# A change to a kernel

A Trainium2 kernel in Tile. Each change is traced through the code before it is run; then its result is given, and at the end why.

## The inputs

From the reference program:

~~~python
D_MODEL = 1024
BATCH = 1
SEQ = 256
DEPTH = 1
PLE_DIM = 256
EPS = 1e-6
GLA_HEADS = 4
GLA_DK = 64
GLA_DV = 128
GLA_LOWRANK = 16
GLA_TAU = 16.0
GLA_CHUNK = 64
DIFF_HEADS = 4
DIFF_DH = 64
DIFF_DV = 2 * DIFF_DH
ROPE_THETA = 500000.0
ROPE_DIM = DIFF_DH // 4
Q_BLOCK = 128
N_GROUPS = 4
EXPERTS_PER_GROUP = 8
N_EXPERTS = N_GROUPS * EXPERTS_PER_GROUP
TOP_K = 2
D_EXPERT = 256
SPLIT_SIZES = (
    GLA_HEADS * GLA_DK,
    GLA_HEADS * GLA_DK,
    GLA_HEADS * GLA_DV,
    GLA_HEADS * GLA_DV,
    GLA_LOWRANK,
    DIFF_HEADS * 2 * DIFF_DH,
    DIFF_HEADS * 2 * DIFF_DH,
    DIFF_HEADS * DIFF_DV,
    D_MODEL,
    D_MODEL,
)
D_IN = sum(SPLIT_SIZES)
kernel_name = "hybrid_gla_diffattn_hmoe_block"
~~~

The reference program's inputs, by name, type and shape:

~~~text
x: float32 [1, 256, 1024]
p: float32 [1, 1, 256, 256]
positions: int32 [1, 256]
attn_norm: float32 [1, 1024]
w_in: float32 [1, 1024, 5136]
w_a2: float32 [1, 16, 256]
b_a: float32 [1, 256]
gla_norm: float32 [1, 128]
lambda_q1: float32 [1, 64]
lambda_k1: float32 [1, 64]
lambda_q2: float32 [1, 64]
lambda_k2: float32 [1, 64]
diff_subln: float32 [1, 128]
w_branch_a: float32 [1, 512, 1024]
w_branch_b: float32 [1, 512, 1024]
w_out: float32 [1, 1024, 1024]
ffn_norm: float32 [1, 1024]
w_router_group: float32 [1, 1024, 4]
b_router_group: float32 [1, 4]
w_router_expert: float32 [1, 1024, 32]
b_router_expert: float32 [1, 32]
w_gate: float32 [1, 32, 1024, 256]
w_up: float32 [1, 32, 1024, 256]
w_down: float32 [1, 32, 256, 1024]
w_ple: float32 [1, 256, 1024]
ple_norm: float32 [1, 1024]
w_ple_gate: float32 [1, 1024, 1024]
final_norm: float32 [1024]
~~~

## The kernel

This version passes the check below. Parts that the changes do not touch are left out, as marked.

~~~python
from contextlib import ExitStack
import numpy as np
import concourse.bass as bass
import concourse.tile as tile
from concourse import mybir
from concourse.masks import make_identity
from concourse._compat import with_exitstack
F32 = mybir.dt.float32
F32R = mybir.dt.float32r
BF16 = mybir.dt.bfloat16
I32 = mybir.dt.int32
U32 = mybir.dt.uint32
AF = mybir.ActivationFunctionType
ALU = mybir.AluOpType
AX = mybir.AxisListType
PSUM = bass.MemoryType.PSUM
P = 128
T = 256
NT = T // P
D = 1024
KC = D // P
EPS = 1e-6
LAMBDA_INIT = 0.2
NEG = -3.0e38
NE = 32
CAP = 32
NQ = NE // 4
FE = 256
NSLOT = 22
NFREE = NSLOT - 12
ROWS = 8
EVERY = 3
W1, W2 = 4, 3
SG = 54
LG0, LG1, LG2 = 1, 1, 1
LATE = 2
WARM = 1, 2, 2, 2
LAG = 7
DUM1, DUM2, DUM3 = 5, 3, 0
C_GQK, C_GV, C_GR, C_AL = 0, 512, 1024, 1536
C_DQ, C_DK, C_DV, C_GA, C_GB = 1552, 2064, 2576, 3088, 4112
class Ordered:
    def __init__(self, tc, engine):
        self.tc, self.engine, self.on = tc, engine, True
    def __getattr__(self, name):
        def call(*args, **kwargs):
            ins = getattr(self.engine, name)(*args, **kwargs)
            return self.tc.keep_in_program_order(ins) if self.on else ins
        return call
@with_exitstack
# ... lines 51 to 56 left out
):
# ... lines 58 to 61 left out
    cst = ctx.enter_context(tc.tile_pool(name="cst", bufs=1))
    slots = ctx.enter_context(tc.tile_pool(name="slots", bufs=1))
    psa = ctx.enter_context(tc.tile_pool(name="psa", bufs=4, space=PSUM))
    psb = ctx.enter_context(tc.tile_pool(name="psb", bufs=4, space=PSUM))
    stage, ext = ExitStack(), []
    wst = stage.enter_context(tc.tile_pool(name="wst", bufs=3))
    def slot(k, shape, dtype, name):
        return (ext[0] if k == NSLOT else slots).tile([P] + shape, dtype, tag=f"S{k}", name=name)
    def by_rows(a):
        return a.rearrange("q (p r) -> q p r", r=ROWS)
    def by_runs(t, n):
        return xh[:, t, :].rearrange("q (r p) -> q p r", r=ROWS)[:, n * 64:(n + 1) * 64, :]
    def acc_bank(name):
        return psa.tile([P, 512], F32, tag="pa", name=name)
    def bank(name):
        return psb.tile([P, 512], F32, tag="pb", name=name)
    V, A, E, Y, Q = (Ordered(tc, e) for e in (nc.vector, nc.scalar, nc.tensor, nc.sync, nc.gpsimd))
    def col(t, a):
        return a[:, t:t + 1]
    xh = cst.tile([P, NT, D], F32, name="xh")
    xn = slot(NSLOT - 1, [NT, D], F32, "xn")
    tmp = slot(9, [2048], F32, "tmp")
    early = slot(6, [2048], F32, "early")
    xsq, g_attn, invf = early[:, 0:D], early[:, 1024:1032], early[:, 1032:1040]
    ang, rnd, tmpa = [early[:, 1080 + 16 * i:1096 + 16 * i].rearrange("p (t j) -> p t j", t=NT) for i in range(3)]
    posT, lsum = early[:, 1072:1074], early[:, 1074:1076]
    av, vecs = tmp[0:KC, 1664:1792], tmp[0:10, 1536:1664]
    posi, posf = tmp[0:NT, 1280:1408].bitcast(I32), tmp[0:NT, 1408:1536]
    wa2, alT = tmp[:, 1024:1280], tmp[:, 1792:2048]
    babc = tmp[:, 0:256]
    lams = tmp[:, 256:512].rearrange("p (i n) -> p i n", i=4)
    rts = tmp[:, 512:1024].rearrange("p (i h n) -> p i h n", i=4, h=16)
    def load_x(t, n):
        Y.dma_start(xn[:, t, n * 512:(n + 1) * 512], xs[t * P:(t + 1) * P, n * 512:(n + 1) * 512])
    load_x(0, 0)
    Y.dma_start(av, attn_norm[0].rearrange("(k p) -> k p", p=P))
    load_x(1, 0)
    Q.dma_start(posi, positions[0].rearrange("(t p) -> t p", p=P))
    wr = cst.tile([P, KC, 40], F32, name="wr")
    brt = cst.tile([P, 40], F32, name="brt")
    warm = cst.tile([P, 1], F32, name="warm")
    V.memset(warm, 0.0)
    A.activation(warm, warm, AF.Sin)
    V.memset(early[:, 0:512], 1.0)
    pw = bank("warm")
    for _ in range(2):
        E.matmul(pw[:, 0:432], early[:, 0:P], early[:, 0:432], start=True, stop=True)
    ident = cst.tile([P, P], F32, name="ident")
    make_identity(nc, ident)
    halfpi = cst.tile([P, 1], F32, name="halfpi")
    Q.memset(halfpi, float(np.float32(np.pi / 2)))
    for j in range(8):
        Q.memset(invf[:, j:j + 1], float(np.float32(500000.0 ** (-j / 8.0))))
    msk = slot(10, [4, P], F32, "msk")
    tri, tru, gmask = msk[:, 0, :], msk[:, 1, :], msk[:, 2:4, :]
    Q.memset(tri, 1.0 / 16.0)
    Q.affine_select(tri, tri, pattern=[[1, P]], compare_op=ALU.is_ge, fill=0.0, base=0, channel_multiplier=-1)
    Q.memset(tri[0:64, 64:128], 0.0)
    Q.memset(tru, 1.0 / 16.0)
    Q.affine_select(tru, tru, pattern=[[-1, P]], compare_op=ALU.is_gt, fill=0.0, base=0, channel_multiplier=1)
    Q.memset(tru[64:128, 0:64], 0.0)
    ind = cst.tile([P, 2], F32, name="ind")
    Q.memset(ind, 0.0)
    Q.memset(ind[0:64, 0:1], 1.0 / 16.0)
    Q.memset(ind[64:128, 1:2], 1.0 / 16.0)
    Q.memset(gmask, 1.0)
    Q.affine_select(gmask, gmask, pattern=[[0, 2], [1, P]], compare_op=ALU.is_ge, fill=0.0, base=0, channel_multiplier=-1)
    Q.memset(gmask[0:64, :, 64:128], 0.0)
    cmask = cst.tile([P, P], F32, name="cmask")
    Q.memset(cmask, 0.0)
    Q.affine_select(cmask, cmask, pattern=[[-1, P]], compare_op=ALU.is_ge, fill=NEG, base=0, channel_multiplier=1)
# ... lines 133 to 135 left out
    iota = cst.tile([P, NE], F32, name="iota")
    Q.iota(iota, pattern=[[1, NE]], base=0, channel_multiplier=0, allow_small_or_imprecise_dtypes=True)
    def rsqrt_steps(y, ss, scale):
        n = y.shape[-1]
        v = cst.tile([P, 8], F32, tag="rs_v", name="rs_v", bufs=2)[:, 0:n]
        a = cst.tile([P, 8], F32, tag="rs_a", name="rs_a", bufs=2)[:, 0:n]
# ... lines 142 to 146 left out
        for _ in range(3):
            yield 1
            if n == 1:
                V.scalar_tensor_tensor(a, y, v, y, ALU.mult, ALU.mult)
            else:
                V.tensor_tensor(a, y, y, ALU.mult)
                V.tensor_tensor(a, a, v, ALU.mult)
            V.scalar_tensor_tensor(y, a, 1.5, y, ALU.add, ALU.mult)
    def rsqrt(ss, n, scale, name):
        y = cst.tile([P, n], F32, tag=f"rs_{name}", name=f"{name}_y")
        for _ in rsqrt_steps(y, ss, scale):
            pass
        return y
    ring = list(range(11, NSLOT - 2)) + [NSLOT - 1, 2, 5, 3, 6, 8, 7, 4, 9, 10, NSLOT - 2, 1, 0, NSLOT]
    ring2 = ring[:15] + ring[19:-1]
    tiles = []
# ... lines 163 to 168 left out
    def slot_of(i):
        return ring[i] if i < len(ring) else ring2[(i - len(ring)) % len(ring2)]
    halves = []
    def refill(n=1, whole=True):
        for _ in range(n):
            i = next(order, None)
            if i is None:
                break
            wt = slot(slot_of(i), [4, 512], F32, f"wt{i}")
            flat = wt.rearrange("p a b -> p (a b)").rearrange("p (k n) -> p k n", k=2)
            kind, q, j = tiles[i]
            if kind == "gu":
                dst = wt.rearrange("p a b -> p (a b)").rearrange("p (r f) -> p r f", r=ROWS)
                wtiles[tiles[i]] = dst
                src = (w_gate, w_up)[j // 4][4 * q + j % 4].rearrange("(p r) f -> p r f", r=ROWS)
                halves.extend([(dst, src)] if whole else [(dst[:, r:r + 4], src[:, r:r + 4]) for r in (0, 4)])
            elif kind == "dq":
                dst = wt.rearrange("p a b -> p (a b)").rearrange("p (e n) -> p e n", e=8)
                wtiles[tiles[i]] = dst
                src = w_down[4 * q:4 * q + 4, :, j * 256:(j + 1) * 256].rearrange("e (k p) n -> p (e k) n", p=P)
                halves.extend((dst[:, 4 * e:4 * e + 4, :], src[:, 4 * e:4 * e + 4, :]) for e in range(2))
            else:
                wtiles[tiles[i]] = flat
                src = w_down[4 * q + j].rearrange("(p k) n -> p k n", p=P) if kind == "d" else \
                    w_ple_gate[j * 256:(j + 1) * 256, :].rearrange("(k p) n -> p k n", p=P)
                halves.extend([(flat, src)] if whole and kind == "d" else [(flat[:, k, :], src[:, k, :]) for k in range(2)])
        while whole and halves:
            Y.dma_start(*halves.pop(0))
    def split(hi, lo, src, gain):
        if gain is None:
            return (A.activation(hi, src, AF.Copy),
                    V.tensor_tensor(lo, src, hi.bitcast(F32), ALU.subtract))
        return (A.activation(hi, src, AF.Copy, scale=gain),
                V.scalar_tensor_tensor(lo, src, gain, hi.bitcast(F32), ALU.mult, ALU.subtract))
    xT = [slot(i, [KC, T], F32R, f"xT{i}") for i in range(2)]
    sinT = cst.tile([P, NT, 8], F32, name="sinT")
    cosT = cst.tile([P, NT, 8], F32, name="cosT")
    def wait(n):
        for _ in range(n):
            yield 1
    def small_loads():
        yield from wait(6)
        for dst, src in ((g_exp, ffn_norm[0].rearrange("(p r) -> p r", r=ROWS)), (babc, b_a.to_broadcast([P, 256])), (vecs[0:8, :], ffn_norm[0].rearrange("(k p) -> k p", p=P)), (vecs[8:9, :], gla_norm), (vecs[9:10, :], diff_subln),
                         *((lams[:, j, :], l.to_broadcast([P, 64])) for j, l in enumerate((lambda_q1, lambda_k1, lambda_q2, lambda_k2)))):
            yield 1
            Y.dma_start(dst, src)
    def rope_steps():
        yield from wait(W1)
        V.tensor_copy(posf, posi)
        yield 1
        pp = bank("pp")
        E.transpose(pp[:, 0:2], posf, ident[0:NT, 0:NT])
        V.tensor_copy(posT, pp[:, 0:2])
        for t in range(NT):
            Q.tensor_scalar(ang[:, t, :], invf, posT[:, t:t + 1], None, ALU.mult)
        MAGIC = 12582912.0
        Q.tensor_scalar(rnd, ang, float(np.float32(1.0 / (2 * np.pi))), MAGIC, ALU.mult, ALU.add)
        Q.tensor_scalar(rnd, rnd, MAGIC, None, ALU.subtract)
        c1 = 201.0 / 32.0
        c2 = 253.0 / 131072.0
        c3 = float(np.float32(2 * np.pi - c1 - c2))
        for c in (c1, c2, c3):
            Q.tensor_scalar(tmpa, rnd, -c, None, ALU.mult)
            Q.tensor_tensor(ang, ang, tmpa, ALU.add)
        Q.tensor_scalar(ang, ang, 3.1415925, -3.1415925, ALU.min, ALU.max)
        yield from wait(W2)
        A.activation(sinT, ang, AF.Sin)
        A.activation(ang, ang, AF.Abs)
        A.activation(cosT, ang, AF.Sin, scale=-1.0, bias=halfpi)
        yield 1
    pv = bank("pv")
    E.transpose(pv[:, 0:8], av, ident[0:8, 0:8])
    V.tensor_copy(g_attn, pv[:, 0:8])
    xps = {}
    def x_transposed(q):
        for t in range(NT):
            xps[q, t] = bank(f"pxT{t}{q}")
            for j in range(4):
                E.transpose(xps[q, t][:, j * P:(j + 1) * P], xn[:, t, (4 * q + j) * P:(4 * q + j + 1) * P], ident)
    def x_parts(k, ts=range(NT)):
        q, j = k // 4, k % 4
        if (q, 0) not in xps:
            x_transposed(q)
        for t in ts:
            split(xT[0][:, k, t * P:(t + 1) * P], xT[1][:, k, t * P:(t + 1) * P], xps[q, t][:, j * P:(j + 1) * P], g_attn[:, k:k + 1])
    scr = cst.tile([P, P], BF16, name="scr")
    ssx = cst.tile([P, NT], F32, name="ssx")
    rstd = []
    ready = []
    def until(what):
        while what not in ready:
            yield 1
    def x_norm():
        yield from wait(4)
        for t in range(NT):
            yield 1
            A.activation(xsq, xn[:, t, :], AF.Square, accum_out=ssx[:, t:t + 1])
        rstd.append(cst.tile([P, NT], F32, name="rstd"))
        yield 1
        yield from rsqrt_steps(rstd[0], ssx, 1.0 / D)
        yield 1
        A.activation(gqk[0], gqk_acc[0], AF.Copy, scale=col(0, rstd[0]))
        V.tensor_scalar(gqk[1], gqk_acc[1], col(1, rstd[0]), None, ALU.mult)
        ready.append("rstd")
    units, raws, parts, fill = [], {}, {}, list(range(NFREE))
    back, side = lanes = [[], []]
    more = slot(NSLOT - 2, [4, 512], F32, "more_r")
    def raw_load(i):
        if i < len(units) and i not in raws and i not in parts and i >= state["i"]:
            src, kc, n, name = units[i][0]
            raws[i] = wst.tile([P, kc, n], F32, tag="w_raw", name=f"{name}_r", bufs=4) if (i + 2) // 4 % 2 else \
                more[:, (i + 2) % 4, :].rearrange("p (k n) -> p k n", k=kc)
            Y.dma_start(raws[i], src.rearrange("(k p) n -> p k n", p=P))
    def part(i):
        if i < len(units) and i not in parts:
            src, kc, n, name = units[i][0]
            if i == 0:
                x_parts(0, [0])
            elif i < KC:
                x_parts(i)
            if units[i][3]:
                tag, bufs = ("w_raw",) * 2 if i == state.get("last") else ("w_h", "w_l"), 4 if i == state.get("last") else None
                parts[i] = [wst.tile([P, kc, n], F32R, tag=tag[c], name=f"{name}_{'hl'[c]}", bufs=bufs) for c in range(2)]
                split(parts[i][0], parts[i][1], raws.pop(i), None)
            else:
                parts[i] = raws.pop(i)
            if i == 0:
                x_parts(0, [1])
    def step(n=1, lane=0):
        for _ in range(n):
            gens = lanes[lane]
            while gens:
                try:
                    waits[lane] = next(gens[0]) or 2
                    break
                except StopIteration:
                    gens.pop(0)
    def both(*gens):
        gens = list(gens)
        while gens:
            for g in list(gens):
                try:
                    next(g)
                except StopIteration:
                    gens.remove(g)
            yield 1
    def run(upto):
        while state["i"] < upto:
            i = state["i"]
            for a in range(8):
                raw_load(i + a)
                if a < 3:
                    part(i + a)
            units[i][1](parts.pop(i))
            state["i"] = i + 1
            part(i + 3)
            raw_load(i + 8)
            if units[i][2]:
                units[i][2]()
            for lane in range(2):
                waits[lane] -= 1
                if waits[lane] <= 0:
                    waits[lane] = 2
                    step(lane=lane)
            if KC <= i < state.get("quiet", i + 1) and i % EVERY == EVERY - 1:
                if fill and not halves:
                    fill.pop()
                    refill(whole=False)
                if halves:
                    Y.dma_start(*halves.pop(0))
    state = {"i": 0}
    waits = [2, 2]
    def mm3(acc, a, b, first, last):
        E.matmul(acc, a[0], b[0], start=first, stop=False)
        E.matmul(acc, a[1], b[0], start=False, stop=False)
        E.matmul(acc, a[0], b[1], start=False, stop=last)
    def stream(aT, nk, w, c0, name, done, mk=acc_bank):
        acc = []
        def emit(k):
            def f(ws):
                if k == 0:
                    acc.extend(mk(f"{name}_{t}") for t in range(NT))
                for t in range(NT):
                    mm3(acc[t], [a[:, k, t * P:(t + 1) * P] for a in aT], [w_[:, 0, :] for w_ in ws], k == 0, k == nk - 1)
            return f
        for k in range(nk):
            units.append(((w[k * P:(k + 1) * P, c0:c0 + 512], 1, 512, f"{name}_{k}"), emit(k),
                          (lambda: done(acc)) if k == nk - 1 else None, True))
    def proj(c0, dst, name, then=None):
        def done(acc):
            for t in range(NT):
                A.activation(dst[t], acc[t], AF.Copy, scale=col(t, rstd[0]))
            if then is not None:
                back.append(then())
        stream(xT, KC, w_in, c0, name, done)
    gq = slot(2, [4, 512], F32, "gq")
    gqk, gv = [gq[:, t, :] for t in range(NT)], [gq[:, 2 + t, :] for t in range(NT)]
    glc = slot(5, [2048], F32, "glc")
    xl = glc[:, 0:512].rearrange("p (t n) -> p t n", t=NT)
    la = glc[:, 512:1024].rearrange("p (t n) -> p t n", t=NT)
    eb = glc[:, 1024:1792].rearrange("p (i n) -> p i n", i=3)
    ke = glc[:, 1792:2048]
    gqk_acc = []
    stream(xT, KC, w_in, C_GQK, "gqk", gqk_acc.extend)
    for i in range(2):
        raw_load(i)
    for t in range(NT):
        load_x(t, 1)
    def x_copied():
        for n in range(2):
            for t in range(NT):
                yield 2
                cs = slice(n * 512, (n + 1) * 512)
                A.activation(by_runs(t, n), by_rows(xn[:, t, cs]), AF.Copy)
    gains = cst.tile([P, 10], F32, name="gains")
    g_ffn, g_gla = gains[:, 0:8], gains[:, 8:9]
    g_exp = cst.tile([P, KC], F32, name="g_exp")
    g_diff = cst.tile([P, 1], F32, name="g_diff")
    nlam = cst.tile([P, 1], F32, name="nlam")
    def small_steps():
        pv = bank("pv2")
        E.transpose(pv[:, 0:10], vecs, ident[0:10, 0:10])
        V.tensor_copy(gains, pv[:, 0:10])
        V.tensor_scalar(g_diff, gains[:, 9:10], 1.0 - LAMBDA_INIT, None, ALU.mult)
        V.tensor_tensor(lams[:, 0::2, :], lams[:, 0::2, :], lams[:, 1::2, :], ALU.mult)
        V.tensor_reduce(lsum, lams[:, 0::2, :], AX.X, ALU.add)
        yield 1
        A.activation(lsum, lsum, AF.Exp)
        V.tensor_tensor(nlam, lsum[:, 1:2], lsum[:, 0:1], ALU.subtract)
        V.tensor_scalar(nlam, nlam, LAMBDA_INIT, None, ALU.subtract)
        yield 1
# ... lines 400 to 402 left out
    def forget(k0):
        def f(ws):
            if k0 == 0:
                pal.append(bank("pal"))
            for c in range(2):
                for k in range(4):
                    E.matmul(pal[0][32 * k:32 * k + 32, 0:T], ws[:, k, 0:32], xT[c][:, k0 + k, :].bitcast(F32),
                             start=k0 == c == 0, stop=k0 > 0 and c == 1)
            if k0:
                V.tensor_copy(alT, pal[0][:, 0:T])
        return f
    def log_gate():
        yield from until("rstd")
        for t in range(NT):
            pl = bank(f"pl{t}")
            E.matmul(pl[:, 0:256], alT[:, t * P:(t + 1) * P], wa2, start=True, stop=True)
            V.scalar_tensor_tensor(xl[:, t, :], pl[:, 0:256], col(t, rstd[0]), babc, ALU.mult, ALU.add)
        V.scalar_tensor_tensor(la, xl, -1.0, xl, ALU.mult, ALU.max)
        A.add_instruction(mybir.InstLoadActFuncSet(name=nc.get_next_instruction_name(), act_func_set_id=6))
        yield LG0
        A.activation(la, la, AF.Exp, scale=-1.0)
        yield LG1
        A.activation(la, la, AF.Ln, bias=1.0)
        yield LG2
        V.scalar_tensor_tensor(la, xl, 0.0, la, ALU.min, ALU.subtract)
        ready.append("la")
    for k0 in range(0, KC, 4):
        units.append(((w_in[k0 * P:(k0 + 4) * P, C_AL:C_AL + P], 4, P, f"w_al{k0}"), forget(k0),
                      (lambda: side.extend([log_gate(), x_copied()])) if k0 else None, False))
    gla = slot(3, [2048], F32, "gla")
    sts = gla[:, 0:1536].rearrange("p (i h j v) -> p i h j v", i=3, h=2, j=2)
    qd = gla[:, 1536:2048].rearrange("p (i n) -> p i n", i=2)
    glb = slot(4, [4, 4, P], F32, "glb")
    osl = slot(6, [4, 4, P], F32, "osl")
    oa, ob = [osl[:, t] for t in range(NT)], [osl[:, 2 + t] for t in range(NT)]
    decT = cst.tile([P, 2, 2 * NT], F32, name="decT")
    states = [None]
    Q.memset(gla[:, 0:1536], 0.0)
    Q.memset(glb[:, 0:2], 0.0)
    attT, qdT = [glb[:, t] for t in range(NT)], []
    ssa = cst.tile([P, NT, 4], F32, name="ssa")
    def gla_steps():
        yield from until("la")
        for t in range(NT):
            pb = bank(f"pb{t}")
            E.matmul(pb[:, 0:256], tri, la[:, t, :], start=True, stop=True)
            E.matmul(pb[:, 256:512], tru, la[:, t, :], start=True, stop=True)
            pd = bank(f"pd{t}")
            for hp in range(2):
                E.matmul(pd[:, 2 * hp:2 * hp + 2], la[:, t, hp * P:(hp + 1) * P], ind, start=True, stop=True)
            A.activation(decT[:, :, 2 * t:2 * t + 2], pd[:, 0:4].rearrange("p (h c) -> p h c", h=2), AF.Exp)
            A.activation(eb[:, 0, :], pb[:, 0:256], AF.Exp)
            A.activation(eb[:, 1, :], pb[:, 0:256], AF.Exp, scale=-1.0)
            A.activation(eb[:, 2, :], pb[:, 256:512], AF.Exp)
            V.scalar_tensor_tensor(qd[:, 0, :], gqk[t][:, 0:256], 0.125, eb[:, 0, :], ALU.mult, ALU.mult)
            V.tensor_tensor(qd[:, 1, :], gqk[t][:, 256:512], eb[:, 1, :], ALU.mult)
            Q.tensor_tensor(ke, gqk[t][:, 256:512], eb[:, 2, :], ALU.mult)
            yield
            pq = bank(f"pq{t}")
            for i in range(2):
                for hp in range(2):
                    E.transpose(pq[:, (2 * i + hp) * P:(2 * i + hp + 1) * P], qd[:, i, hp * P:(hp + 1) * P], ident)
            qkT = glb[:, 2 + t].rearrange("p (a b) c -> p a b c", a=2)
            V.tensor_copy(glb[:, 2 + t], pq.rearrange("p (a c) -> p a c", a=4))
            qdT.append(qkT)
            yield
            pas = [bank(f"pa{t}{j}") for j in range(2)]
            for hp in range(2):
                for j in range(2):
                    r = slice(64 * j, 64 * j + 64)
                    E.matmul(pas[j][:, hp * P:(hp + 1) * P], qkT[r, 1, hp, :], qkT[r, 0, hp, :], start=True, stop=True)
            for j in range(2):
                V.copy_predicated(attT[t][:, j::2, :], gmask.bitcast(I32), pas[j][:, 0:256].rearrange("p (h c) -> p h c", h=2))
            yield 1
            for c in range(2 if t < NT - 1 else 1):
                rc = slice(64 * c, 64 * c + 64)
                pu = bank(f"pu{t}{c}")
                for h in range(4):
                    E.matmul(pu[64 * (h % 2):64 * (h % 2) + 64, (h // 2) * P:(h // 2 + 1) * P],
                                     ke[rc, h * 64:(h + 1) * 64], gv[t][rc, h * P:(h + 1) * P], start=True, stop=True)
                st = sts[:, 2 * t + c]
                for j in range(2):
                    r = slice(64 * j, 64 * j + 64)
                    for hp in range(2):
                        src = pu[r, hp * P:(hp + 1) * P]
                        if states[-1] is None:
                            V.tensor_copy(st[r, hp, j, :], src)
                        else:
                            V.scalar_tensor_tensor(st[r, hp, j, :], states[-1][r, hp, j, :],
                                                           decT[r, hp, 2 * t + c:2 * t + c + 1], src, ALU.mult, ALU.add)
                states.append(st)
            yield
        for t in range(NT):
            po = bank(f"po{t}")
            cs = [c for c in range(2) if states[2 * t + c] is not None]
            def intra(h, c=None):
                r = slice(0, P) if c is None else slice(64 * c, 64 * c + 64)
                E.matmul(po[r, h * P:(h + 1) * P], attT[t][:, h, r], gv[t][:, h * P:(h + 1) * P], start=h == 0,
                                 stop=h == 3 and c not in cs)
            for h in range(3):
                intra(h)
            for c in range(2):
                intra(3, c)
            for c in cs:
                for hp in range(2):
                    E.matmul(po[64 * c:64 * c + 64, hp * 256:(hp + 1) * 256], qdT[t][:, 0, hp, 64 * c:64 * c + 64],
                                     states[2 * t + c][:, hp].rearrange("p j v -> p (j v)"), start=False, stop=hp == 1)
            for h in range(4):
                A.activation(scr, po[:, h * P:(h + 1) * P], AF.Square, accum_out=ssa[:, t, h:h + 1])
            V.tensor_copy(oa[t].rearrange("p h v -> p (h v)"), po)
            yield 1
        fill.append(0)
    proj(C_GV, gv, "gv", gla_steps)
    dqk_s = slot(7, [NT, 2, 8, 64], F32, "dqk")
    dqk = [dqk_s[:, t] for t in range(NT)]
    dvs = slot(8, [4, 512], F32, "dvs")
    dv, sr = [dvs[:, t] for t in range(NT)], [dvs[:, 2 + t] for t in range(NT)]
    ssb = cst.tile([P, NT, 4], F32, name="ssb")
    def rotate():
        for t in range(NT):
            x1 = dqk[t].rearrange("p a h d -> p (a h) d")[:, :, 0:8]
            x2 = dqk[t].rearrange("p a h d -> p (a h) d")[:, :, 8:16]
            cb = cosT[:, t, :].unsqueeze(1).to_broadcast([P, 16, 8])
            sbc = sinT[:, t, :].unsqueeze(1).to_broadcast([P, 16, 8])
            rt = [rts[:, i] for i in range(4)]
            Q.tensor_tensor(rt[0], x1, cb, ALU.mult)
            Q.tensor_tensor(rt[1], x2, sbc, ALU.mult)
            Q.tensor_tensor(rt[2], x2, cb, ALU.mult)
            Q.tensor_tensor(rt[3], x1, sbc, ALU.mult)
            Q.tensor_tensor(x1, rt[0], rt[1], ALU.subtract)
            Q.tensor_tensor(x2, rt[2], rt[3], ALU.add)
        return diff_steps()
    def diff_steps():
        dTs = slot(3, [2, NT, 4, P], F32, "dTs")
        yield 1
        for t in range(NT):
            for i in range(2):
                pt = bank(f"pdT{t}{i}")
                for h in range(4):
                    E.transpose(pt[:, h * P:(h + 1) * P], dqk[t][:, i, 2 * h:2 * h + 2, :].rearrange("p c d -> p (c d)"), ident)
                V.tensor_copy(dTs[:, i, t], pt.rearrange("p (h t) -> p h t", h=4))
                yield 1
# ... lines 545 to 547 left out
        mx = cst.tile([P, NT, 8], F32, name="mx")
        sm = cst.tile([P, NT, 8], F32, name="sm")
        def scores(t):
# ... lines 551 to 553 left out
            for g in range(ng // 2):
                pps = [bank(f"psc{t}{g}{c}") for c in range(2)]
                for j in range(per):
                    h = g * per + j
                    for c in range(2):
                        r = slice(64 * c, 64 * c + 64)
                        E.matmul(pps[c][:, j * nk * P:(j + 1) * nk * P], dTs[r, 0, t, h, :], dTs[r, 1, 0:nk, h, :], start=True, stop=True)
                for c in range(2):
                    pv3 = pps[c].rearrange("p (j k) -> p j k", j=per)
                    hs = slice(4 * c + g * per, 4 * c + (g + 1) * per)
                    sl = s[:, hs, :]
                    if nk > 1:
                        A.activation(sl[:, :, 0:(nk - 1) * P], pv3[:, :, 0:(nk - 1) * P], AF.Copy)
                    V.tensor_tensor(sl[:, :, (nk - 1) * P:], pv3[:, :, (nk - 1) * P:], cmask.unsqueeze(1).to_broadcast([P, per, P]), ALU.add)
                    V.tensor_reduce(mx[:, t, hs], sl, AX.X, ALU.max)
                    V.tensor_scalar(mx[:, t, hs], mx[:, t, hs], -0.125, None, ALU.mult)
                    yield 1
        def exps(t):
            for hc in range(8):
                A.activation(ss[t][:, hc, :], ss[t][:, hc, :], AF.Exp, scale=0.125, bias=mx[:, t, hc:hc + 1], accum_out=sm[:, t, hc:hc + 1])
                if hc % 2:
                    yield 1
        def weights(t):
            s = ss[t]
            V.reciprocal(sm[:, t], sm[:, t])
            V.tensor_scalar(sm[:, t, 4:8], sm[:, t, 4:8], nlam, None, ALU.mult)
            for h in range(4):
                V.tensor_scalar(s[:, 4 + h, :], s[:, 4 + h, :], sm[:, t, 4 + h:5 + h], None, ALU.mult)
                V.scalar_tensor_tensor(s[:, h, :], s[:, h, :], sm[:, t, h:h + 1], s[:, 4 + h, :], ALU.mult, ALU.add)
                yield 1
        def outputs(t):
            nk, s, wT = t + 1, ss[t], wTs[t]
            for kt in range(nk):
                pt = bank(f"pwT{t}{kt}")
                for h in range(4):
                    E.transpose(pt[:, h * P:(h + 1) * P], s[:, h, kt * P:(kt + 1) * P], ident)
                V.tensor_copy(wT[:, kt], pt.rearrange("p (h t) -> p h t", h=4))
                yield 1
            yield 1
            po = bank(f"pob{t}")
            for h in range(4):
                for kt in range(nk):
                    E.matmul(po[:, h * P:(h + 1) * P], wT[:, kt, h, :], dv[kt][:, h * P:(h + 1) * P],
                             start=kt == 0, stop=kt == nk - 1)
            V.tensor_copy(ob[t].rearrange("p h v -> p (h v)"), po)
            for h in range(4):
                A.activation(scr, po[:, h * P:(h + 1) * P], AF.Square, accum_out=ssb[:, t, h:h + 1])
                if h == 1:
                    yield 1
# ... lines 603 to 616 left out
    def gate_r(acc):
        for t in range(NT):
            A.activation(sr[t], acc[t], AF.Copy, scale=col(t, rstd[0]))
        back.append(head_steps(1))
    def gate_r_steps():
        sgr.append(slot(7, [NT, 512], F32, "sgr"))
        for t in range(NT):
            yield 1
            A.activation(sgr[0][:, t, :], sr[t], AF.Sigmoid)
    def gate_ab(b, n):
        def done(acc):
            if b == n == 0:
                side.append(gate_r_steps())
                side.append(head_steps(0))
            for t in range(NT):
                A.activation(sg[t][:, b, n * 512:(n + 1) * 512], acc[t], AF.Sigmoid, scale=col(t, rstd[0]))
        return done
    oTs, sgr = {}, []
    def head_steps(b):
        o, ss = ((oa, ssa), (ob, ssb))[b]
        r = cst.tile([P, 4 * NT], F32, name=f"ro{b}")
        yield from rsqrt_steps(r, ss.rearrange("p t h -> p (t h)"), 1.0 / P)
        for t in range(NT):
            (Q, V)[b].tensor_tensor(o[t], o[t], r[:, 4 * t:4 * t + 4].unsqueeze(2).to_broadcast([P, 4, P]), ALU.mult)
            if b == 0:
                Q.tensor_tensor(o[t], o[t], sr[t].rearrange("p (h v) -> p h v", h=4), ALU.mult)
# ... lines 643 to 647 left out
        for t in range(NT):
            pt = bank(f"poT{t}{b}")
            for h in range(4):
                E.transpose(pt[:, h * P:(h + 1) * P], o[t][:, h, :], ident)
            sl = [oT[:, i, :, t * P:(t + 1) * P] for i in range(2)]
            split(sl[0], sl[1], pt.rearrange("p (h t) -> p h t", h=4), (g_gla, g_diff)[b])
            yield 2
    stream(xT, KC, w_in, C_GR, "gr", gate_r)
    for n in range(2):
        for b in range(2):
            stream(xT, KC, w_in, (C_GA, C_GB)[b] + n * 512, f"sg{b}{n}", gate_ab(b, n))
    run(SG)
    A.activation(warm, warm, AF.Sigmoid)
    run(len(units) - 12)
    Q.memset(wr[:, :, 4:8], 0.0)
    Q.memset(brt[:, 4:8], NEG)
    Y.dma_start(wr[:, :, 0:4], w_router_group[0].rearrange("(p r) g -> p r g", r=ROWS))
    Y.dma_start(wr[:, :, 8:40], w_router_expert[0].rearrange("(p r) g -> p r g", r=ROWS))
    Q.tensor_tensor(wr, wr, g_exp.unsqueeze(2).to_broadcast([P, KC, 40]), ALU.mult)
    Y.dma_start(brt[:, 0:4], b_router_group.to_broadcast([P, 4]))
    Y.dma_start(brt[:, 8:40], b_router_expert.to_broadcast([P, NE]))
    run(len(units) - 4)
    for lane in (1, 0):
# ... lines 671 to 674 left out
    def branch(b, n):
        def done(acc):
            for t in range(NT):
                sl = sg[t][:, b, n * 512:(n + 1) * 512]
                V.tensor_tensor(sl, acc[t], sl, ALU.mult)
            if b == 1:
                back.append(merge_steps(n))
        return done
    def merge_steps(n):
        if n == 0:
            mT.extend(slot(i, [KC, T], F32R, f"mT{i}") for i in range(2))
        for t in range(NT):
            sl = sg[t][:, 0, n * 512:(n + 1) * 512]
            V.tensor_tensor(sl, sl, sg[t][:, 1, n * 512:(n + 1) * 512], ALU.add)
        yield 5 - n
        for t in range(NT):
            pt = bank(f"pmT{t}{n}")
            for j in range(4):
                k = 4 * n + j
                E.transpose(pt[:, j * P:(j + 1) * P], sg[t][:, 0, k * P:(k + 1) * P], ident)
            sl = [mT[i][:, 4 * n:4 * n + 4, t * P:(t + 1) * P] for i in range(2)]
            split(sl[0], sl[1], pt.rearrange("p (k t) -> p k t", k=4), None)
# ... lines 697 to 705 left out
    def inv_root(y, ms):
        V.scalar_tensor_tensor(y, ms[0], EPS, ms[1], ALU.add, ALU.add)
        Q.tensor_tensor(y, y, mhalf, ALU.pow)
    def norm2(t):
        inv_root(col(t, rstd2), (ss2[:, t, 0:1], ss2[:, t, 1:2]))
    ss2 = cst.tile([P, NT, 2], F32, name="ss2")
    ph1, h1T = {}, {}
    def h1_half(t, n):
        cs = slice(n * 512, (n + 1) * 512)
        V.tensor_tensor(by_runs(t, n), by_rows(accw[t][n]), by_runs(t, n), ALU.add)
    def h1_turn(t, n, copy=None):
        ph1[t, n] = bank(f"ph1T{t}{n}")
        for j in range(4):
            k = 4 * n + j
            E.transpose(ph1[t, n][:, j * P:(j + 1) * P], xh[:, t, k * P:(k + 1) * P], ident)
        h1T[t, n] = wst.tile([P, 1, 512], F32, tag="w_raw", name=f"h1T{t}{n}", bufs=4)
        if (t, n) == (1, 1):
            V.tensor_copy(h1T[t, n][:, 0, :], ph1[t, n])
        else:
            A.activation(h1T[t, n][:, 0, :], ph1[t, n], AF.Copy)
    def h1_square(t, n):
        A.activation(accw[t][n], xh[:, t, n * 512:(n + 1) * 512], AF.Square, scale=1.0 / 32, accum_out=ss2[:, t, n:n + 1])
    def out_mm(t, n, k, ws):
        mm3(accw[t][n], [a[:, k, t * P:(t + 1) * P] for a in mT], [w_[:, 0, :] for w_ in ws], k == 0, k == KC - 1)
    def out_unit(k, n):
        def f(ws):
            if k == 0 and n == 0:
                accw.extend([acc_bank(f"wo{m}_{t}") for m in range(2)] for t in range(NT))
            if 2 * k + n < 2 * KC - 3:
                for t in range(NT):
                    out_mm(t, n, k, ws)
# ... lines 737 to 755 left out
        return f
    for k in range(KC):
        for n in range(2):
            units.append(((w_out[k * P:(k + 1) * P, n * 512:(n + 1) * 512], 1, 512, f"wo{n}_{k}"), out_unit(k, n),
                          (lambda: fill.extend(range(2))) if (k, n) == (1, 1) else None, True))
    state["last"] = len(units) - 1
    state["quiet"] = len(units) - 8
# ... lines 763 to 768 left out
    def logits(t, n):
        for j in range(4):
            k = 4 * n + j
            E.matmul(prs[t][:, 0:40], h1T[t, n][:, 0, j * P:(j + 1) * P], wr[:, k, :], start=k == 0, stop=k == KC - 1)
    logits(0, 0)
    h1_turn(1, 0)
# ... lines 775 to 783 left out
    ext.append(ctx.enter_context(tc.tile_pool(name="ext", bufs=1, reuse_waits="tile")))
    refill()
    Y.on = False
    wk = ctx.enter_context(tc.tile_pool(name="wk", bufs=1, reuse_waits="tile"))
    misc = wk.tile([P, D], F32, name="misc")
# ... lines 789 to 791 left out
    def xg_tile(name):
        return wk.tile([P, KC, P], F32, tag="xg", name=name)
    def ys_tile(q):
        if q < 2:
            return wk.tile([P, D], F32, tag="xg", name=f"ys{q}")
        if not late_s:
            late_s.append(slot(NSLOT, [4, 512], F32, "late"))
        return late_s[0][:, 0:2, :].rearrange("p a b -> p (a b)")
    onesb = wk.tile([P, P], BF16, name="onesb")
    Q.memset(onesb, 1.0)
    trib = scr
    Q.affine_select(trib, onesb, pattern=[[1, P]], compare_op=ALU.is_ge, fill=0.0, base=0, channel_multiplier=-1)
    def transposed(dst, t, name):
        for q in range(2):
            pt = bank(f"{name}{t}{q}")
            for j in range(4):
                k = 4 * q + j
                E.transpose(pt[:, j * P:(j + 1) * P], xh[:, t, k * P:(k + 1) * P], ident)
            V.tensor_tensor(dst[:, 4 * q:4 * q + 4, :], pt.rearrange("p (k t) -> p k t", k=4),
                                    g_exp[:, 4 * q:4 * q + 4].unsqueeze(2).to_broadcast([P, 4, P]), ALU.mult)
    lg = wk.tile([P, NT, 40], F32, name="lg")
    Mb = wk.tile([P, NT, NE], BF16, name="Mb")
    comb = wrf[:, 0:64].rearrange("p (t e) -> p t e", t=NT)
    rk = wk.tile([P, NT, NE], F32, name="rk")
    def sm(shape, name, dt=F32):
        return wk.tile([P] + shape, dt, name=f"r_{name}")
# ... lines 818 to 822 left out
    def one_hot(q, t):
        if q not in dfs:
            dfs[q] = wk.tile([P, NT, 4, CAP], BF16, tag="df", name=f"df{q}")
            pqs[q] = wk.tile([P, NT, 4 * CAP], F32, tag="pq", name=f"pq{q}")
        df = dfs[q][:, t]
        yield V.tensor_tensor(df, rk[:, t, 4 * q:4 * q + 4].unsqueeze(2).to_broadcast([P, 4, CAP]),
                              iota[:, 0:CAP].unsqueeze(1).to_broadcast([P, 4, CAP]), ALU.subtract)
        yield V.tensor_scalar(pqs[q][:, t, :], df.rearrange("p e s -> p (e s)"), 1.0, col(t, rstd2), ALU.is_equal, ALU.mult)
    def gather(q, t):
        if q not in pgs:
            pgs[q] = [bank(f"pxg{q}{kk}") for kk in range(2)]
        for kk in range(2):
            for j in range(4):
                k = 4 * kk + j
                E.matmul(pgs[q][kk][:, j * P:(j + 1) * P], xh[:, t, k * P:(k + 1) * P], pqs[q][:, t, :],
                         start=t == 0 and j == 0, stop=t == NT - 1 and j == 3)
                yield 1
    def route(t):
        yield V.scalar_tensor_tensor(lg[:, t, :], prs[t][:, 0:40], col(t, rstd2), brt, ALU.mult, ALU.add)
        yield V.max(g8[:, t, :], lg[:, t, 0:8])
        yield V.max_index(gi8[:, t, :], g8[:, t, :], lg[:, t, 0:8])
        yield V.tensor_tensor(pen[:, t, :], iota[:, 0:4], gi8[:, t, 0:1].to_broadcast([P, 4]), ALU.not_equal)
        yield V.scalar_tensor_tensor(em[:, t, :].rearrange("p (g j) -> p g j", g=4), pen[:, t, :].unsqueeze(2).to_broadcast([P, 4, 8]),
                                     NEG, lg[:, t, 8:40].rearrange("p (g j) -> p g j", g=4), ALU.mult, ALU.add)
        yield V.max(e8[:, t, :], em[:, t, :])
        yield V.max_index(ei8[:, t, :], e8[:, t, :], em[:, t, :])
        yield V.tensor_tensor(oh[:, t], iota.unsqueeze(1).to_broadcast([P, 2, NE]), ei8[:, t, 0:2].unsqueeze(2).to_broadcast([P, 2, NE]),
                              ALU.is_equal)
        yield V.tensor_tensor(Mb[:, t, :], oh[:, t, 0, :], oh[:, t, 1, :], ALU.add)
        sl = pk[:, t * NE:(t + 1) * NE]
        for u in range(t):
            E.matmul(sl, onesb, Mb[:, u, :], start=u == 0, stop=False)
        E.matmul(sl, trib, Mb[:, t, :], start=t == 0, stop=True)
        ready.append(f"pk{t}")
        keep_warm((DUM2, DUM3)[t])
        yield V.tensor_tensor(rk[:, t, :], sl, Mb[:, t, :], ALU.mult)
        yield from one_hot(0, t)
        for i, _ in enumerate(gather(0, t)):
            if i > 2:
                yield from until("pk1")
    def keep_warm(n):
        idle = bank("idle") if n else None
        for _ in range(n):
            E.matmul(idle[:, 0:P], ident, ident, start=True, stop=True)
    keep_warm(DUM1)
    routes = [route(t) for t in range(NT)]
    for _ in range(LAG):
        next(routes[0])
    while routes:
        for r in list(routes):
            if next(r, None) is None:
                routes.remove(r)
    def late():
        ngm, gex, gp = sm([NT, 1], "ngm"), sm([8], "gex"), sm([NT], "gp")
        nem, pe, pw = sm([NT, 1], "nem"), sm([NT, 2], "pe"), sm([NT], "pw")
        A.activation(ngm, g8[:, :, 0:1], AF.Copy, scale=-1.0)
        A.activation(nem, e8[:, :, 0:1], AF.Copy, scale=-1.0)
        for t in range(NT):
            A.activation(gex, lg[:, t, 0:8], AF.Exp, bias=ngm[:, t, :], accum_out=gp[:, t:t + 1])
            A.activation(pe[:, t, :], e8[:, t, 0:2], AF.Exp, bias=nem[:, t, :], accum_out=pw[:, t:t + 1])
        V.tensor_tensor(pw, pw, gp, ALU.mult)
        V.reciprocal(pw, pw)
        V.tensor_tensor(pe, pe, pw.unsqueeze(2).to_broadcast([P, NT, 2]), ALU.mult)
        V.tensor_tensor(oh, oh, pe.unsqueeze(3).to_broadcast([P, NT, 2, NE]), ALU.mult)
        V.tensor_tensor(comb, oh[:, :, 0, :], oh[:, :, 1, :], ALU.add)
    def counts():
        pc = bank("pc")
        for t in range(NT):
            E.matmul(pc[:, 0:NE], onesb, Mb[:, t, :], start=t == 0, stop=t == NT - 1)
        cmax = wk.tile([P, 1], F32, name="cmax")
        over = wk.tile([P, 1], I32, name="over")
        V.tensor_reduce(cmax, pc[:, 0:NE], AX.X, ALU.max)
        V.tensor_scalar(over, cmax, CAP + 0.5, None, ALU.is_gt)
        return over
# ... lines 897 to 929 left out
    def ple_steps():
# ... lines 931 to 939 left out
        one = cmask[0:64, :]
# ... lines 941 to 954 left out
        sse = wk.tile([P, NT, 2], F32, name="sse")
# ... lines 956 to 972 left out
        pw = pwb.rearrange("p (t e s) -> p t e s", t=NT, e=4)
# ... lines 974 to 1041 left out
        py = [bank(f"py{q}{n}") for n in range(2)]
# ... lines 1043 to 1066 left out
    one1 = wk.tile([P, 1], F32, name="one1")
    Q.memset(one1, 1.0)
    last_h, last_o = misc[:, 0:512], slot(NSLOT, [2 * LATE, P], F32R, "oT_last")
    for c in range(LATE):
# ... lines 1071 to 1073 left out
        wsl[q] = wk.tile([P, 1], F32, name=f"wsl{q}")
    last_ys, hn_ = [], []
    first = tiles.index(("gu", NQ - 1, 6))
    def own_order():
        hn_.append(slot(slot_of(first - 4), [NT, D], F32, "hn"))
        for t in range(NT):
            for n in range(2):
                cs = slice(n * 512, (n + 1) * 512)
                V.tensor_tensor(by_rows(hn_[0][:, t, cs]), by_rows(yp[t][n]), by_runs(t, n), ALU.add)
    def outs_of(c, i):
        if not last_ys:
            last_ys.append(wk.tile([P, 2, 2, 256], F32R, tag="xg", name="ys_last"))
        return [last_ys[0][:, (LATE * i + c) % 2, j, :] for j in range(2)]
    def down(c, i):
        q = NQ - LATE + c
        wt, py = wtiles.pop(("dq", q, i)), bank(f"pyq{c}{i}")
        for f in range(2):
            for e in range(4):
                E.matmul(py[32 * e:32 * e + 32, 0:256], hTs[q][:, f, 32 * e:32 * e + 32], wt[:, 2 * e + f, :],
                         start=f == 0, stop=f == 1)
        split(*outs_of(c, i), py[:, 0:256], None)
# ... lines 1095 to 1097 left out
    V.on = A.on = E.on = Q.on = True
    h2T = [slot((ring[15], ring[17])[c], [KC, T], F32R, f"h2T{c}") for c in range(2)]
    pg, wgs, pzs = {}, {}, {}
    def scatter(c, i):
        if c == 0:
            pzs[i] = bank(f"pz{i}")
        for t in range(NT):
            for j, y in enumerate(outs_of(c, i)):
                E.matmul(pzs[i][:, t * 256:(t + 1) * 256], oTs_[NQ - LATE + c][:, t, :], y,
                         start=c == t == j == 0, stop=c == LATE - 1 and t == j == 1)
        if c == LATE - 1:
            sl = hn[:, :, i * 256:(i + 1) * 256]
            V.tensor_tensor(sl, pzs[i].rearrange("p (t n) -> p t n", t=NT), sl, ALU.add)
    def wg_parts(i):
        raw = wtiles.pop(("wg", 0, i))
        wgs[i] = [slot(slot_of(first + 2 * i + c), [2, D], F32R, f"wg{i}{c}") for c in range(2)]
        for k in range(2):
            A.activation(wgs[i][0][:, k, :], raw[:, k, :], AF.Copy)
        return [lambda k=k: V.tensor_tensor(wgs[i][1][:, k, :], raw[:, k, :], wgs[i][0][:, k, :].bitcast(F32), ALU.subtract)
                for k in range(2)]
    def turn(i):
        pt = bank(f"ph2T{i}")
        for j in range(2):
            for t in range(NT):
                E.transpose(pt[:, j * T + t * P:j * T + (t + 1) * P], hn[:, t, (2 * i + j) * P:(2 * i + j + 1) * P], ident)
        los = wg_parts(i)
        los[0]()
        split(*[h[:, 2 * i:2 * i + 2, :].rearrange("p k t -> p (k t)") for h in h2T], pt, None)
        los[1]()
    def gate(i, k, c, t, n):
        if (t, n) not in pg:
            pg[t, n] = acc_bank(f"pg{t}{n}")
        E.matmul(pg[t, n], h2T[c == 1][:, 2 * i + k, t * P:(t + 1) * P], wgs[i][c == 2][:, k, n * 512:(n + 1) * 512],
                 start=i == k == c == 0, stop=i == 3 and k == 1 and c == 2)
# ... lines 1132 to 1146 left out
    sso = [[wk.tile([P, 1], F32, name=f"sso{t}{j}") for j in range(2 + t)] for t in range(NT)]
    ro = [wk.tile([P, 1], F32, name=f"ro_{t}") for t in range(NT)]
    b00, b01, b10, h0, h1 = (0, 0, 512, 0), (0, 512, 1024, 1), (1, 0, 512, 0), (1, 512, 768, 1), (1, 768, 1024, 2)
    def at(p_):
        t, a, b, j = p_
        return pg[t, a // 512][:, a % 512:a % 512 + b - a]
    def sig(p_):
        A.activation(at(p_), at(p_), AF.Sigmoid)
    def mul(p_):
        t, a, b, j = p_
        V.tensor_tensor(at(p_), at(p_), ple[:, t, a:b], ALU.mult)
    def add(p_):
        t, a, b, j = p_
        V.tensor_tensor(hn[:, t, a:b], at(p_), hn[:, t, a:b], ALU.add)
    def square(p_):
        t, a, b, j = p_
        A.activation(pg[0, 0][:, 0:b - a], hn[:, t, a:b], AF.Square, scale=1.0 / 32, accum_out=sso[t][j])
    def square_v(p_):
        t, a, b, j = p_
        V.scalar_tensor_tensor(pg[0, 1][:, 0:b - a], hn[:, t, a:b], 1.0 / D, hn[:, t, a:b], ALU.mult, ALU.mult,
                               accum_out=sso[t][j])
    def normed(t, a, b, engine=Q):
        engine.tensor_tensor(sgs[:, t, a:b], hn[:, t, a:b], rows[:, 1, a:b], ALU.mult)
    def scaled(t, a, b, queue=Y):
        sl = sgs[:, t, a:b]
        A.activation(sl, sl, AF.Copy, scale=ro[t])
        queue.dma_start(outs[t * P:(t + 1) * P, a:b], sl)
    def finished(t, a, b):
        sl = hn[:, t, a:b]
        V.scalar_tensor_tensor(sl, sl, ro[t], rows[:, 1, a:b], ALU.mult, ALU.mult)
        Y.dma_start(outs[t * P:(t + 1) * P, a:b], sl)
    def root(t):
        if t:
            V.tensor_tensor(sso[t][0], sso[t][0], sso[t][1], ALU.add)
        inv_root(ro[t], (sso[t][0], sso[t][-1]))
# ... lines 1182 to 1191 left out
_INS = ['x', 'p', 'positions', 'attn_norm', 'w_in', 'w_a2', 'b_a', 'gla_norm', 'lambda_q1', 'lambda_k1',
# ... lines 1193 to 1195 left out
_OUTS = [((1, 256, 1024), 'float32')]
def kernel(**inputs):
# ... lines 1198 to 1204 left out
    for name in _INS:
        a = _np.ascontiguousarray(inputs[name])
        arrays[f"in_{name}_dram"] = a
        args.append(nc.dram_tensor(f"in_{name}_dram", a.shape, _mybir.dt.from_np(a.dtype), kind="ExternalInput").ap())
    for i, (shape, dtype) in enumerate(_OUTS):
        dt = _mybir.dt.from_np(_np.dtype(dtype))
        args.append(nc.dram_tensor(f"out_{i}_dram", shape, dt, kind="ExternalOutput").ap())
# ... lines 1212 to 1217 left out
~~~

## The check

Each version is built for the chip and then run in the instruction-level simulator with its race detector on. The run must end, and the outputs must be finite and agree with the reference within bounds. A version can fail by a data race, a semaphore race, a deadlock, NaN or inf, wrong values, a read of memory that it has not written, or a refusal by the build. The simulator fills memory that was never written with NaN and refuses most reads of bytes that still belong to an earlier tile. Tile gives a tile its slot at its first write; tiles of one tag take their slots in the order in which the code first writes them, while other ready work may be reordered; a deadlock over slots is found when the kernel is built.

## Change 1, to the kernel above

~~~diff
--- before.py
+++ after.py
@@ -95,17 +95,15 @@
         Y.dma_start(xn[:, t, n * 512:(n + 1) * 512], xs[t * P:(t + 1) * P, n * 512:(n + 1) * 512])
     load_x(0, 0)
     Y.dma_start(av, attn_norm[0].rearrange("(k p) -> k p", p=P))
-    load_x(1, 0)
     Q.dma_start(posi, positions[0].rearrange("(t p) -> t p", p=P))
     wr = cst.tile([P, KC, 40], F32, name="wr")
     brt = cst.tile([P, 40], F32, name="brt")
     warm = cst.tile([P, 1], F32, name="warm")
     V.memset(warm, 0.0)
+    pw = bank("warm")
+    for n in (496, 496, 64):
+        E.matmul(pw[:, 0:n], warm.to_broadcast([P, P]), warm.to_broadcast([P, n]), start=True, stop=True)
     A.activation(warm, warm, AF.Sin)
-    V.memset(early[:, 0:512], 1.0)
-    pw = bank("warm")
-    for _ in range(2):
-        E.matmul(pw[:, 0:432], early[:, 0:P], early[:, 0:432], start=True, stop=True)
     ident = cst.tile([P, P], F32, name="ident")
     make_identity(nc, ident)
     halfpi = cst.tile([P, 1], F32, name="halfpi")
@@ -244,7 +242,11 @@
         for t in range(NT):
             xps[q, t] = bank(f"pxT{t}{q}")
             for j in range(4):
-                E.transpose(xps[q, t][:, j * P:(j + 1) * P], xn[:, t, (4 * q + j) * P:(4 * q + j + 1) * P], ident)
+                src, dst = xn[:, t, (4 * q + j) * P:(4 * q + j + 1) * P], xps[q, t][:, j * P:(j + 1) * P]
+                if q == 0:
+                    E.matmul(dst, src, ident, start=True, stop=True)
+                else:
+                    E.transpose(dst, src, ident)
     def x_parts(k, ts=range(NT)):
         q, j = k // 4, k % 4
         if (q, 0) not in xps:
@@ -282,9 +284,7 @@
     def part(i):
         if i < len(units) and i not in parts:
             src, kc, n, name = units[i][0]
-            if i == 0:
-                x_parts(0, [0])
-            elif i < KC:
+            if 0 < i < KC:
                 x_parts(i)
             if units[i][3]:
                 tag, bufs = ("w_raw",) * 2 if i == state.get("last") else ("w_h", "w_l"), 4 if i == state.get("last") else None
@@ -293,7 +293,7 @@
             else:
                 parts[i] = raws.pop(i)
             if i == 0:
-                x_parts(0, [1])
+                x_parts(0)
     def step(n=1, lane=0):
         for _ in range(n):
             gens = lanes[lane]
@@ -370,8 +370,9 @@
     ke = glc[:, 1792:2048]
     gqk_acc = []
     stream(xT, KC, w_in, C_GQK, "gqk", gqk_acc.extend)
-    for i in range(2):
-        raw_load(i)
+    raw_load(0)
+    load_x(1, 0)
+    raw_load(1)
     for t in range(NT):
         load_x(t, 1)
     def x_copied():
@@ -437,7 +438,6 @@
     oa, ob = [osl[:, t] for t in range(NT)], [osl[:, 2 + t] for t in range(NT)]
     decT = cst.tile([P, 2, 2 * NT], F32, name="decT")
     states = [None]
-    Q.memset(gla[:, 0:1536], 0.0)
     Q.memset(glb[:, 0:2], 0.0)
     attT, qdT = [glb[:, t] for t in range(NT)], []
     ssa = cst.tile([P, NT, 4], F32, name="ssa")
@@ -495,18 +495,18 @@
         for t in range(NT):
             po = bank(f"po{t}")
             cs = [c for c in range(2) if states[2 * t + c] is not None]
-            def intra(h, c=None):
-                r = slice(0, P) if c is None else slice(64 * c, 64 * c + 64)
-                E.matmul(po[r, h * P:(h + 1) * P], attT[t][:, h, r], gv[t][:, h * P:(h + 1) * P], start=h == 0,
-                                 stop=h == 3 and c not in cs)
-            for h in range(3):
-                intra(h)
-            for c in range(2):
-                intra(3, c)
-            for c in cs:
-                for hp in range(2):
-                    E.matmul(po[64 * c:64 * c + 64, hp * 256:(hp + 1) * 256], qdT[t][:, 0, hp, 64 * c:64 * c + 64],
-                                     states[2 * t + c][:, hp].rearrange("p j v -> p (j v)"), start=False, stop=hp == 1)
+            rc = [slice(64 * c, 64 * c + 64) for c in range(2)]
+            for h in range(4):
+                for c in range(2):
+                    E.matmul(po[rc[c], h * P:(h + 1) * P], attT[t][rc[c], h, rc[c]], gv[t][rc[c], h * P:(h + 1) * P],
+                             start=h == 0, stop=h == 3 and c not in cs)
+            for hp in range(2):
+                for j in range(2):
+                    for c in cs:
+                        h = 2 * hp + (j + c) % 2
+                        r = rc[h % 2]
+                        E.matmul(po[rc[c], h * P:(h + 1) * P], qdT[t][r, 0, hp, rc[c]], states[2 * t + c][r, hp, h % 2, :],
+                                 start=False, stop=hp == j == 1)
             for h in range(4):
                 A.activation(scr, po[:, h * P:(h + 1) * P], AF.Square, accum_out=ssa[:, t, h:h + 1])
             V.tensor_copy(oa[t].rearrange("p h v -> p (h v)"), po)
~~~

### Trace

**1. The hunks.**
- H1: `load_x(1, 0)` leaves the head. The warm-up matmuls read `warm` broadcast, with widths 496, 496 and 64, into `pw` (tag `pb`). The memset of `early[:, 0:512]` goes.
- H2: for `q == 0` the x transposes become `E.matmul(dst, src, ident)` into the `pxT` banks.
- H3: `part(0)` calls `x_parts(0)` for both token tiles after the weight split.
- H4: `load_x(1, 0)` is issued between `raw_load(0)` and `raw_load(1)`.
- H5: the memset of `gla[:, 0:1536]` (`sts`, slot S3) goes.
- H6: the output matmuls into the banks `po{t}` become K=64 pieces, on operand partitions `rc[c]` or `r` and output partitions `rc[c]`.

**2. H1, warm-up.** `V.memset(warm, 0.0)` precedes the matmuls, so they read zeros. 496 fp32 columns fit one 512-column bank. The later `A.activation(warm, warm, AF.Sin)` writes a tracked tile, so Tile draws a write-after-read edge. The operands have partition step one and a free step of 0. On a zero step for TensorE operands the Trainium skill does not say, so a refusal stays a minor open risk.

Does `early` lose a needed write? `xsq` is only an output. `g_attn` at 1024, `invf` at 1032, `posT` at 1072 and `lsum` at 1074 lie above column 512 and have their own writers. The first write of tag S6 is now the `invf` memset, still before any write to `osl`.

**3. H1/H4, load of x.** Is `xn[:, 1, 0:512]` written before it is read in trace order? `x_transposed` is reached only through `part`, called from `run`. The first printed `run(SG)` comes well after the new `load_x(1, 0)`. `x_norm` and `x_copied` are generators stepped from `run`. The read follows the load.

**4. H2.** A matmul gives `lhsT.T @ rhs = src.T @ ident = src.T`, with K=128, M=128 and N=128 in fp32. Four of them fill columns 0-127 up to 384-511 of one bank, each with `start=True`. Each start clears bits and leaves data, and nothing accumulates, so all four blocks survive. All use the full array.

**5. H3.** `part(0)` runs `split` of the weights, then `x_parts(0)` with `ts=range(NT)`. Both t are covered before `units[0][1]` emits the first `mm3`. `xT[.][:, 0, :]` is complete.

**6. H5, reads of `sts`.** The writes are `st[r, hp, j, :]` with `r = 64j:64j+64`, the diagonal blocks only. The recurrence reads `states[-1][r, hp, j, :]`, also diagonal. The new matmul reads `states[2t+c][r, hp, h % 2, :]` with `r = rc[h % 2]`, so the j index equals the partition half. For t=0, `cs=[1]` reads `states[1] = sts[:,0]`. For t=1, `cs=[0,1]` reads `sts[:,1]` and `sts[:,2]`. All three are written in the first loop (c=0,1 for t=0 and c=0 for t=1). No unwritten byte is read. `qd` in `gla[:,1536:]` is written before its transposes and becomes the first write of the tile.

**7. H6, values of the intra part.** `attT[t]` is indexed [key, head, query]. `gmask` is zero for keys 0-63 with queries 64-127, and the causal select zeroes keys 64-127 with queries 0-63. So only the diagonal 64×64 blocks are non-zero, and `attT[rc, h, rc]` against `gv[rc, h]` gives the same sum. In the inter part, `qdT[t][r, 0, hp, rc[c]]` holds the 64 key dims of head `2hp + h%2 = h`, matched with that head's state. Over j=0,1, each c visits both heads of `hp`. The arithmetic is right.

**8. H6, written-bits.**
- h=0, c=0 has `start=True` and clears the bank on quadrants 0-1. h=0, c=1 clears quadrants 2-3.
- h=1..3 find clear bits and overwrite their own columns.
- The inter matmuls find set bits and add.

For t=0 the c=0 group stops at h=3 and the c=1 group at `hp == j == 1`. The flags are consistent.

**9. H6, row tiles in one bank.** The Trainium skill, "TensorE: Matmul & The Clock Gate", says the row tile is given by the start partition of `lhsT`/`rhs` and the column tile by the output's start partition. It also says matmuls in distinct row groups run concurrently, starting about 4 ns apart. The old matmuls into `po` all had K=128, one row tile. The new sequence as (row, column, columns written):

- Intra, any t: (0,0), (64,64), (0,0), (64,64), and so on. Row tile 0 writes quadrants 0-1 and row tile 64 writes quadrants 2-3. The row tiles differ within one bank, but the quadrants are disjoint.
- Inter, t=0, c=1: hp0 j0 gives h=1, (64,64), columns 128-255. hp0 j1 gives h=0, (0,64), columns 0-127. hp1 j0 gives h=3, (64,64). hp1 j1 gives h=2, (0,64).
- Inter, t=1: hp0 j0 gives c0 h0 (0,0), then c1 h1 (64,64). hp0 j1 gives c0 h1 (64,0), then c1 h0 (0,64). hp1 repeats this pattern.

Do two row tiles write the same bank × quadrant with nothing between them? At t=0, the matmul for h=1 from rows 64-127 and the next one for h=0 from rows 0-63 both write partitions 64-127 of `po0`, back to back. At t=1, (0,0) and (64,0) both write quadrants 0-1, with only one matmul on the other half between them.

**10. What orders them?** Both are TensorE instructions. `keep_in_program_order` fixes issue order, and Tile gives two TensorE instructions queue order only, which is not enough across row tiles. No data dependency through another engine lies between them, since all operands were ready before the group began. In-order start and end do not prevent overlap of concurrent tiles.

The Trainium skill, "PSUM — Partial Sum Buffer", states that different row tiles cannot use one bank at the same time and that software must synchronise them. It reports a collision for two such writes of one tiling mode into one bank × quadrant, and disjoint columns do not help, as each bank is one RAM per partition. The existing code respects this: `pas[j]` and `pps[c]` use one bank per row tile, and `pu{t}{c}` has a single row tile `rc`. The new `po` breaks it. This is a PSUM bank conflict.

**11. Remaining places.** The readers `A.activation(scr, po...)` and `V.tensor_copy(oa, po)` are unchanged and serialised by Tile per bank. The number of `pb` tiles is the same. The memset of `glb[:, 0:2]` stays for `copy_predicated`. Lines 400-402 and parts of `run` are left out, and nothing above rests on them.

**12. Forecast.** The moved load, the matmul transposes and the removed memsets close, and the values in H6 are correct on paper. The zero-step warm-up operand could be refused at build, but no printed line shows this. The row-tile conflict in `po0` is present on every schedule. It appears at the latest at the second inter matmul of t=0, or already in the intra pair if judged per whole bank. A builder check might report it as a refusal, but the expected first failure is a PSUM bank conflict.

Verdict before the run: it fails with a data race (chance of passing: 24 in 100).

### Result

The version failed with a data race.

~~~text
PsumBankConflict: PSUM bank conflict (core 0): PE WRITE(po0_813) and the earlier PE WRITE(po0_813) both use PSUM bank 6, partitions 64-95, and nothing orders them: the earlier instruction is PE instruction #277 and engine PE is only synchronized with PE instructions through #242. PSUM collision: two Tensor Engine matmuls from different row tiles (stationary operands at SBUF partitions 64 and 0, tiling mode 64x64) write the same PSUM bank quadrant (partitions 64-127 and 64-127) without ordering. The PE array runs different row tiles of one tiling mode concurrently; on trn2 this is NRT error 1004 (PSUM_COLLISION) at 4 or more fp32 columns per matmul and silently wrong sums at 1-2 columns.
Prior Instruction I-822 :  PE Matmult out=[dt.float32@po0_813_set+32896:[[512, 64], [1, 128]]] in=[dt.float32@gla_148_set+131200:[[2048, 64], [1, 128]], dt.float32@glb_149_set+132160:[[2048, 64], [1, 64]]] start_tensor_calc=False stop_tensor_calc=False tile_size=(64, 64) tile_position=(64, 64) 
Current Instruction I-823 :  PE Matmult out=[dt.float32@po0_813_set+32768:[[512, 64], [1, 128]]] in=[dt.float32@gla_148_set:[[2048, 64], [1, 128]], dt.float32@glb_149_set+1088:[[2048, 64], [1, 64]]] start_tensor_calc=False stop_tensor_calc=False tile_size=(64, 64) tile_position=(0, 64) 
~~~

## Trying a fix

Steps 9 and 10 found this: I-822 is the inter matmul of head 1 into `po0` (rows 64, columns 64), I-823 that of head 0 (rows 0, columns 64). Giving each row tile its own bank keeps the K=64 pieces and the dropped memset.

~~~diff
--- before.py
+++ after.py
@@ -494,10 +494,10 @@
             yield
         for t in range(NT):
-            po = bank(f"po{t}")
+            pos = [bank(f"po{t}{j}") for j in range(2)]
             cs = [c for c in range(2) if states[2 * t + c] is not None]
             rc = [slice(64 * c, 64 * c + 64) for c in range(2)]
             for h in range(4):
                 for c in range(2):
-                    E.matmul(po[rc[c], h * P:(h + 1) * P], attT[t][rc[c], h, rc[c]], gv[t][rc[c], h * P:(h + 1) * P],
+                    E.matmul(pos[c][rc[c], h * P:(h + 1) * P], attT[t][rc[c], h, rc[c]], gv[t][rc[c], h * P:(h + 1) * P],
                              start=h == 0, stop=h == 3 and c not in cs)
             for hp in range(2):
@@ -506,9 +506,14 @@
                         h = 2 * hp + (j + c) % 2
                         r = rc[h % 2]
-                        E.matmul(po[rc[c], h * P:(h + 1) * P], qdT[t][r, 0, hp, rc[c]], states[2 * t + c][r, hp, h % 2, :],
-                                 start=False, stop=hp == j == 1)
+                        E.matmul(pos[h % 2][rc[c], h * P:(h + 1) * P], qdT[t][r, 0, hp, rc[c]], states[2 * t + c][r, hp, h % 2, :],
+                                 start=hp == 0 and h % 2 != c, stop=hp == 1)
+            pv3 = [b.rearrange("p (h v) -> p h v", h=4) for b in pos]
+            for c in range(2):
+                V.tensor_copy(oa[t][rc[c]], pv3[c][rc[c]])
+            for c in cs:
+                sl = oa[t][rc[c], 1 - c::2, :]
+                V.tensor_tensor(sl, pv3[1 - c][rc[c], 1 - c::2, :], sl, ALU.add)
             for h in range(4):
-                A.activation(scr, po[:, h * P:(h + 1) * P], AF.Square, accum_out=ssa[:, t, h:h + 1])
-            V.tensor_copy(oa[t].rearrange("p h v -> p (h v)"), po)
+                A.activation(scr, oa[t][:, h, :], AF.Square, accum_out=ssa[:, t, h:h + 1])
             yield 1
         fill.append(0)
~~~

Bank 0 now takes only rows 0-63 and bank 1 only rows 64-127. The two off-diagonal head groups get their own start, and the vector adds read only blocks that were written, with one PSUM input each. Two of four `pb` banks are held per token tile, which fits. What remains is a flag slip, or a fault in later code that the first one hid; both look unlikely. Chance of passing: 84 in 100.

The patched version passed the check.

The pass confirms that one bank per row tile clears the conflict and that the partial sums add up right in the simulator; the patched version was not run on a chip. It cures the fault at t=0 and t=1 and keeps the K=64 pieces and the dropped memset. It takes a second `pb` bank per token tile and gives up accumulation wholly in PSUM: vector adds join the banks, and the squares wait for them.

## Why change 1 failed

The rule is in the Trainium skill, "PSUM — Partial Sum Buffer": different row tiles must not use one bank at once, and two such writes of one tiling mode into one bank × quadrant raise error 1004 at 4 or more fp32 columns. These write 128 columns, so on trn2 the pair falls in that case. Before the change, every matmul into `po` spanned all 128 operand rows, one row tile, and queue order was enough.

The trace in hindsight. The forecast was right. Steps 9 and 10 decided it, and both hold. The runs settle two doubts: the zero-step `warm.to_broadcast` operands were built without refusal, and the check goes by bank × quadrant, as the intra pair in one bank raised nothing before the failing pair. The t=1 conflict of (0,0) with (64,0) was not reached, and the patched version does not have it. There the intra pair no longer shares a bank either. Step 11 is wrong in one point: the definition of `run` is printed whole, and it is other lines that are left out. The forecast did not rest on this.

To carry over. When a K=128 matmul is split into pieces whose operands start at different SBUF partitions, list each piece's row tile and output quadrants in issue order. Pieces from different row tiles of one tiling mode that write the same PSUM bank quadrant, even in disjoint columns, need separate banks, or a wait or an explicit drain. The rule quoted above names the whole bank, while the error was measured, and is checked here, by bank quadrant; a bank for each row tile satisfies both.
